# A change to a kernel

A Trainium2 kernel in raw Bass. Each change is traced through the code before it is run; then its result is given, and at the end why.

## The inputs

From the reference program:

~~~python
D_MODEL = 1024
BATCH = 1
SEQ = 1024
DEPTH = 1
CHUNK = 64
N_MIXERS = 3
N_HEADS = 16
HEAD_DIM = D_MODEL // N_HEADS
Q_BLOCK = 128
SG_CHUNK = 128
SG_WIDTH = D_MODEL
SG_GROUPS = 8
SG_GROUP_DIM = SG_WIDTH // SG_GROUPS
CONV_WIDTH = 31
D_FF = 4 * D_MODEL
N_A = (DEPTH + 2) // N_MIXERS
N_B = (DEPTH + 1) // N_MIXERS
N_C = DEPTH // N_MIXERS
EPS = 1e-6
D_MIX = D_MODEL
D_POOL = D_MIX // 4
POOL_WINDOWS = (2, 4, 8, 16)
N_POOL_GROUPS = len(POOL_WINDOWS)
POOL_GROUP = D_POOL // N_POOL_GROUPS
D_RWKV = D_MIX - D_POOL
HEAD_SIZE = 64
N_RWKV_HEADS = D_RWKV // HEAD_SIZE
D_DECAY_LORA = 64
D_AAA_LORA = 64
D_GATE_LORA = 128
D_RWKV_IN = 3 * D_RWKV + D_DECAY_LORA + D_AAA_LORA + D_GATE_LORA
D_IN = D_POOL + D_RWKV_IN
N_GROUPS = 4
EXPERTS_PER_GROUP = 8
N_EXPERTS = N_GROUPS * EXPERTS_PER_GROUP
TOP_K = 2
D_EXPERT = D_MODEL // 4
ROW_BLOCK = 128
LN_EPS = 1e-5
LNX_EPS = 64e-5
DEEPNORM_ALPHA = (2.0 * DEPTH) ** 0.25
DEEPNORM_BETA = (8.0 * DEPTH) ** -0.25
def setup_inputs(seed=0):
    out = dict(first_inputs(seed))
    for name, value in second_inputs(seed + 1).items():
        if name != "x":
            out[name + "_2"] = value
    return out
def setup_inputs(seed=0):
    import zlib
    import numpy as np
    out = dict(_drawn_inputs(seed))
    spreads = {}
    factors = {'norm_mix': 4.219,
     'fox_q_norm': 5.695,
     'fox_k_norm': 6.257,
     'a0_2': 4.622,
     'k_k_2': 23.644,
     'k_a_2': 3.193,
     'lnx_b_2': 28.92,
     'ln1_b_2': 3.768,
     'router_group_b_2': 4.998,
     'router_expert_b_2': 7.635,
     'ln2_b_2': 5.52,
     'w_up_2': 4.148,
     'lnx_g_2': 3.401}
    for name, (base, spread) in spreads.items():
        noise = np.random.default_rng([zlib.crc32(name.encode()), seed]).standard_normal(out[name].shape)
        drawn = base * np.exp(spread * noise) if base else spread * noise
        out[name] = __import__('jax').numpy.asarray(drawn.astype(out[name].dtype))
    for name, factor in factors.items():
        out[name] = (out[name] * factor).astype(out[name].dtype)
    return out
~~~

## The kernel

This version passes the check below. Parts that the changes do not touch are left out, as marked.

~~~python
from contextlib import ExitStack
import concourse.bass as bass
from concourse import mybir
F32 = mybir.dt.float32
BF16 = mybir.dt.bfloat16
I32 = mybir.dt.int32
U32 = mybir.dt.uint32
ALU = mybir.AluOpType
ACT = mybir.ActivationFunctionType
AX = mybir.AxisListType
P = 128
S = 1024
D = 1024
TT = S // P
KT = D // P
NB = 512
HEADS = 16
# ... lines 18 to 34 left out
    def sem(self, name):
        handle = self.stack.enter_context(self.nc.semaphore(f"{self.tag}_{name}"))
        USED.append(handle)
        return handle
# ... lines 39 to 52 left out
def constants(nc, scope):
    ident = scope.sb("ident", [P, P])
# ... lines 55 to 58 left out
    with Scope(nc, "cst") as c, nc.Block() as block:
# ... lines 60 to 62 left out
        def _(pool):
            nc.gpsimd.memset(ident[:], 0.0).then_inc(cleared, 1)
# ... lines 65 to 69 left out
            for m in (ident, ident16):
# ... lines 71 to 77 left out
    return ident, ones, cumul, ident16, future16
def column_sums(nc, acc, pmod, ones):
    for m in range(2 * KT):
        last = nc.tensor.matmul(pmod[:, m:m + 1], lhsT=acc[m // KT][:, (m % KT) * P:(m % KT + 1) * P],
                                rhs=ones[:, 0:1], start=True, stop=True)
# ... lines 83 to 106 left out
def stage_norm_qkv(nc, x, cols1, w_ada, w_f, b_f, w_qkv, qk_gain, main, xres, modc, cols, silu, hT, wf, fb, ss, f_rows, gates, norm, gain, ident):
# ... lines 108 to 120 left out
    with Scope(nc, "qkv") as s:
# ... lines 122 to 145 left out
        xn_act, xn_dve, turned, taken_a, taken_v = (s.sem(n) for n in "xn_act xn_dve turned taken_a taken_v".split())
# ... lines 147 to 159 left out
        def part_at(c, i, name):
            return 7 * (4 * c + i) + PARTS.index(name) + 1
# ... lines 162 to 167 left out
        with nc.Block() as block:
# ... lines 169 to 188 left out
            def _(pe):
                def product(c, i, name):
                    at = mm_at[c, i, name] - 1
                    if at >= 8:
# ... lines 193 to 195 left out
                        else:
                            pe.wait_ge(part, max(part_at(before[0], before[1], r) for r in READS[before[2]]))
# ... lines 198 to 214 left out
                def turn(r):
# ... lines 216 to 221 left out
                    for j in range(HT):
                        last = nc.tensor.transpose(ps[:, r % TB, j * P:(j + 1) * P], xn[:, half * HT + j, c * P:(c + 1) * P], ident[:])
                    last.then_inc(turned, 1)
# ... lines 225 to 246 left out
                for r in range(KT):
                    turn(r)
# ... lines 249 to 251 left out
                for r in range(KT, 2 * KT):
                    turn(r)
# ... lines 254 to 258 left out
                for j in range(4):
                    last = nc.tensor.transpose(ps[:, mod_turn_bank, j * P:(j + 1) * P], mod_rows[:, j * P:(j + 1) * P], ident[:])
# ... lines 261 to 280 left out
            def _(act):
                def squares(c, i, name):
# ... lines 283 to 285 left out
                    act.wait_ge(part, part_at(c, i, name))
# ... lines 287 to 289 left out
                def first(c, i):
                    act.wait_ge(mm, mm_at[c, i, "m1"])
                    if c or i:
                        before = (4 * c + i - 1) // 4, (4 * c + i - 1) % 4
                        act.wait_ge(part, part_at(before[0], before[1], "u2"))
                    nc.scalar.copy(first_copy, ps[:, bank_of[c, i, "m1"], 0:HN]).then_inc(taken, 1)
# ... lines 296 to 321 left out
                for r in range(0, 2 * KT, 2):
                    act.wait_ge(turned, r + 1)
                    nc.scalar.copy(hT[:, r % KT, (r // KT) * NB:(r // KT + 1) * NB], ps[:, r % TB, :]).then_inc(taken_a, 1)
                act.wait_ge(mm_mod, 1)
                nc.scalar.copy(mod_rows, ps[:, mod_bank, :]).then_inc(rows_taken, 1)
# ... lines 327 to 333 left out
                nc.scalar.copy(fparts, ps[:, 6:8, :].rearrange("p a b -> p (a b)")).then_inc(f_copied, 1)
                for c in range(CHUNKS):
                    for i in range(4):
                        first(c, i)
# ... lines 338 to 349 left out
            def _(dve):
# ... lines 351 to 374 left out
                def add(c, i, name, out, product, other):
                    dve.wait_ge(mm, mm_at[c, i, product])
                    tt(out, ps[:, bank_of[c, i, product], 0:HN], other, ALU.add).then_inc(part, 1)
# ... lines 378 to 383 left out
                def gather(c, i):
# ... lines 385 to 387 left out
                    dve.wait_ge(part, part_at(c, i, "u2"))
# ... lines 389 to 392 left out
                    dve.wait_ge(part, part_at(c, i, "u3"))
# ... lines 394 to 398 left out
                    dve.wait_ge(part, part_at(c, i, "u4"))
# ... lines 400 to 402 left out
                    dve.wait_ge(part, part_at(c, i, "c12"))
# ... lines 404 to 454 left out
                nc.vector.tensor_reduce(sel[:], ident[:].rearrange("p (g h) -> p h g", g=4)[:, 0:HEADS, :], AX.X, ALU.add
# ... lines 456 to 468 left out
                for r in range(1, 2 * KT, 2):
                    dve.wait_ge(turned, r + 1)
# ... lines 471 to 487 left out
                sum_rows(A21, A11, A21, ALU.subtract)
                column_sum(0, 2)
                column_sum(0, 3)
                dve.wait_ge(tokens, 2)
                sum_rows(S4, A12, S2, ALU.subtract)
                dve.wait_ge(mm_f, 1)
                gates_step = log_gates()
                next(gates_step)
                for c in range(CHUNKS):
                    if c == 2:
                        dve.wait_ge(f_out, 16)
                    for i in range(4):
                        gather(c, i)
                        next(gates_step, None)
                        if c == NORMED and i == 0:
                            inverse_norms()
                    if c + 1 < CHUNKS:
                        for n in range(4):
                            column_sum(c + 1, n)
                    if c + 1 == NORMED:
                        mean_squares()
                dve.wait_ge(part, 28 * CHUNKS)
            @block.gpsimd
            def _(pool):
                pool.wait_ge(set_up, 3)
                for w in range(2):
                    q = main[:, :, w * D:w * D + P].rearrange("p t (h d) -> p t h d", d=HD)
                    nc.gpsimd.tensor_tensor(q, q, norm[:, :, w * HEADS:w * HEADS + 2].unsqueeze(3).to_broadcast([P, TT, 2, HD]),
                                            ALU.mult).then_inc(staged, 1)
                pool.wait_ge(staged, 2)
ORDER = (7, 0, 6, 1, 5, 2, 4, 3)
HEAD_PAIRS = HEADS // 2
STEPS = HEAD_PAIRS * TT
class Turns:
    def __init__(self):
        self.at = {}
    def add(self, *key):
        self.at[key] = len(self.at)
    def __getitem__(self, key):
        return self.at[key]
def attention_turns():
    first = Turns()
    for r in range(4):
        first.add("qk", 0, r)
    for g in range(STEPS):
        p, pos = g // TT, g % TT
        for c in range(parts_of(g)):
# ... lines 535 to 545 stand in the diff
def parts_of(g):
    return tile_of(g) // 4 + 1
def part_at(g, c):
    return 12 * (g // TT) + sum(parts_of(j) for j in range(g % TT)) + c
def stage_attention(nc, x, xres, qkv, norm, gain, tail, f_rows, w_ada, w_o, silu, ada_acc, ident, ident16, future16):
    first = attention_turns()
    with Scope(nc, "att") as s:
        frow = s.sb("frow", [P, 2, 2, S])
        logits = [s.sb("logits_long", [P, 2, S]), s.sb("logits_short", [P, 2, NB])]
        probT = [s.sb("probT_long", [P, 2, S]), s.sb("probT_short", [P, 2, NB])]
        nmax = s.sb("nmax", [P, 4, 2, 2])
        rsum = s.sb("rsum", [P, 2, 2, 4, 2])
        rinv = s.sb("rinv", [P, 2, 2, 4, 2])
        rwide = tail[:, 2 * D:3 * D].rearrange("p (a b c) -> p a b c", a=2, b=4)
        rT = tail[:, 3 * D:3 * D + NB]
        wa = s.sb("wa", [P, 2, D])
        score = s.ps("score", [P, 4, NB])
        turn = s.ps("turn", [P, 2, NB])
        po = s.ps("po", [P, 2, NB])
        wa_in = [s.sem("wa_in0"), s.sem("wa_in1")]
        f_in = [s.sem("f_in0"), s.sem("f_in1")]
        staged = s.sem("staged")
        scored = [s.sem("scored0"), s.sem("scored1")]
        turned = [s.sem("turned0"), s.sem("turned1")]
# ... lines 570 to 581 stand in the diff
                for p in range(HEAD_PAIRS + 2):
                    if p < 2:
                        sp.dma_start(frow[:, p, :, :], f_rows[2 * p:2 * p + 2, :].partition_broadcast(P)).then_inc(f_in[p], 16)
                        continue
                    k = p - 2
                    for c in range(4):
                        n = 4 * k + c
                        if n >= 2:
                            sp.wait_ge(wa_used, n - 1)
                        sp.dma_start(wa[:, c % 2, :], w_ada[k * P:(k + 1) * P, (2 + c) * D:(3 + c) * D]).then_inc(wa_in[c % 2], 16)
                    if p == 3:
                        for half in range(2):
                            sp.dma_start(xres[:, half * TT // 2:(half + 1) * TT // 2, :],
                                         x[half * NB:(half + 1) * NB, :].rearrange("(t p) d -> p t d", p=P)).then_inc(x_back, 16)
                    sp.wait_ge(maxed, 24 * (p - 1))
                    if p < HEAD_PAIRS:
                        sp.dma_start(frow[:, p % 2, :, :], f_rows[2 * p:2 * p + 2, :].partition_broadcast(P)
                                     ).then_inc(f_in[p % 2], 16)
                    sp.dma_start(qkv[:, :, cols(1, p - 2)], w_o[p - 2]).then_inc(wo_in, 16)
                sp.wait_ge(wo_in, 16 * HEAD_PAIRS)
                sp.wait_ge(x_back, 32)
            @block.tensor
            def _(pe):
                def turn_qk(p, r):
                    if r == 0 and p:
                        pe.wait_ge(staged, 2 * p)
                    at = first["qk", p, r]
                    if at:
                        pe.wait_ge(left[0], at)
# ... lines 611 to 621 stand in the diff
                        n = min(4, i + 1 - 4 * c)
                        diagonal = c == i // 4
                        for h in range(2):
                            hp = slice(h * HD, (h + 1) * HD)
                            ins = nc.tensor.matmul(score[:, 2 * (m % 2) + h, 0:n * P].rearrange("p (a b) -> p a b", b=P),
                                                   lhsT=qkv[hp, i, cols(0, p)], rhs=qkv[hp, 4 * c:4 * c + n, cols(1, p)],
                                                   start=True, stop=not diagonal)
                            if not diagonal:
                                ins.then_inc(scored[h], 1)
                        if diagonal:
                            for h in range(2):
                                nc.tensor.matmul(score[:, 2 * (m % 2) + h, (i % 4) * P:(i % 4 + 1) * P], lhsT=ident16[:],
                                                 rhs=future16[:], start=False, stop=True).then_inc(scored[h], 1)
                def turn_p(g, c):
                    i = tile_of(g)
                    for h in range(2):
                        at = (first["p", g, c], part_at(g, c))[h]
# ... lines 639 to 644 stand in the diff
                        last.then_inc(turned[h], 1)
                def with_v(g):
                    p, pos, i = g // TT, g % TT, tile_of(g)
                    if p and pos % 4 == 0:
                        pe.wait_ge(o_left, o_lefts(p - 1, pos // 4))
                    at = slot_in_bank(i) * P
                    for j in range(i + 1):
                        if j % 4 == 0:
                            pe.wait_ge(left[0], first["p", g, j // 4] + 1)
                            pe.wait_ge(left[1], part_at(g, j // 4) + 1)
                        for h in range(2):
                            last = nc.tensor.matmul(po[h * HD:(h + 1) * HD, pos // 4, at:at + P],
                                                    lhsT=qkv[:, j, 2 * D + p * P + h * HD:2 * D + p * P + (h + 1) * HD],
                                                    rhs=probT[g % 2][:, h, j * P:(j + 1) * P], start=(j == 0), stop=(j == i))
# ... lines 659 to 687 stand in the diff
            def _(dve):
                def row_max(g, c):
                    p, i = g // TT, tile_of(g)
                    m = part_at(g, c)
                    w = min(NB, (i + 1) * P - c * NB)
                    if g % TT == 0 and c == 0:
                        dve.wait_ge(f_in[p % 2], 16 * (p // 2) + 16)
                    for h in range(2):
                        dve.wait_ge(scored[h], m + 1)
                        if g >= 2:
                            dve.wait_ge(turned[h], (first["p", g - 2, c], part_at(g - 2, c))[h] + 1)
                        if c:
                            dve.wait_ge(maxed, 2 * part_at(g, 0) + h + 1)
                        nc.vector.tensor_tensor_reduce(out=logits[g % 2][:, h, c * NB:c * NB + w],
                                                       in0=score[:, 2 * (m % 2) + h, 0:w],
                                                       in1=frow[:, p % 2, h, c * NB:c * NB + w], scale=-1.0,
                                                       scalar=nmax[:, g % 4, h, 0:1] if c else 3e38, op0=ALU.add, op1=ALU.min,
                                                       accum_out=nmax[:, g % 4, h, c:c + 1]).then_inc(maxed, 1)
                def take_p(g, c):
                    w = min(NB, (tile_of(g) + 1) * P - c * NB)
                    dve.wait_ge(turned[1], part_at(g, c) + 1)
                    if g >= 2:
                        dve.wait_ge(ov, g - 1)
                    nc.vector.tensor_copy(probT[g % 2][:, 1, c * NB:c * NB + w], turn[:, 1, 0:w]).then_inc(left[1], 1)
# ... lines 712 to 719 stand in the diff
                                                po[:, half, at * P:(at + n) * P].rearrange("p (a b) -> p a b", b=P),
                                                rT[:, at * P:(at + n) * P].rearrange("p (a b) -> p a b", b=P),
                                                ALU.mult).then_inc(o_left, 1)
                def ada(k, c):
                    n = 4 * k + c
                    dve.wait_ge(wa_in[c % 2], 16 * (n // 2) + 16)
                    if k == 0:
                        nc.vector.tensor_scalar(ada_acc[c], wa[:, c % 2, :], silu[:, 0:1], None, ALU.mult).then_inc(wa_used, 1)
                        return
                    dve.wait_ge(wa_used, n - 3)
                    nc.vector.scalar_tensor_tensor(out=ada_acc[c], in0=wa[:, c % 2, :], scalar=silu[:, k:k + 1], in1=ada_acc[c],
                                                   op0=ALU.mult, op1=ALU.add).then_inc(wa_used, 1)
                for g in range(2):
                    for c in range(parts_of(g)):
                        row_max(g, c)
                for g in range(STEPS):
                    p, pos = g // TT, g % TT
                    for c in range(parts_of(g)):
# ... lines 738 to 755 stand in the diff
            def _(act):
                def take_qk(p, r):
                    act.wait_ge(turned[0], first["qk", p, r] + 1)
                    dst = qkv[:, 4 * (r % 2):4 * (r % 2) + 4, cols(r // 2, p)]
                    src = turn[:, 0, :].rearrange("p (a b) -> p a b", b=P)
                    if r < 2:
                        nc.scalar.copy(dst, src).then_inc(left[0], 1)
                    else:
                        nc.scalar.activation(dst, src, ACT.Identity, scale=gain[:, 2:3]).then_inc(left[0], 1)
                def take_p(g, c):
                    w = min(NB, (tile_of(g) + 1) * P - c * NB)
                    act.wait_ge(turned[0], first["p", g, c] + 1)
# ... lines 768 to 778 stand in the diff
                    act.wait_ge(maxed, 2 * part_at(g, last) + h + 1)
                    nc.scalar.activation(logits[g % 2][:, h, 0:(i + 1) * P], logits[g % 2][:, h, 0:(i + 1) * P], ACT.Exp,
                                         scale=-1.0, bias=nmax[:, g % 4, h, last:last + 1],
                                         accum_out=rsum[:, p % 2, pos // 4, slot_in_bank(i), h:h + 1]).then_inc(exped, 1)
                for r in range(4):
                    take_qk(0, r)
                exps(0, 0)
                exps(0, 1)
                for g in range(STEPS):
                    p, pos = g // TT, g % TT
                    take_p(g, 0)
                    if g + 1 < STEPS:
                        exps(g + 1, 0)
                    if parts_of(g) == 2:
                        take_p(g, 1)
                    if g + 1 < STEPS:
# ... lines 795 to 805 stand in the diff
                    for w in range(2):
                        heads = slice(w * HEADS + 2 * p, w * HEADS + 2 * p + 2)
                        q = qkv[:, :, cols(w, p)].rearrange("p t (h d) -> p t h d", d=HD)
                        nc.gpsimd.tensor_tensor(q, q, norm[:, :, heads].unsqueeze(3).to_broadcast([P, TT, 2, HD]),
                                                ALU.mult).then_inc(staged, 1)
# ... lines 811 to 817 stand in the diff
                    if p + 1 < HEAD_PAIRS:
                        stage(p + 1)
                    if p:
                        widen(p - 1, 1)
                    widen(p, 0)
                widen(HEAD_PAIRS - 1, 1)
FPAIRS = FT // 2
QB = NB // 2
def finish_pass(nc, dve, C, gate, xres, t1, ended, base, copied):
    m1, m5, m6, m7, m2, m4, m3 = (C[:, i, :] for i in range(7))
    done = [0]
    def step(ins):
        done[0] += 1
        ins.then_inc(ended, 1)
        return base + done[0]
    def row(c, t, n, from_step):
        cs = slice(n * NB, (n + 1) * NB)
        dve.wait_ge(ended, from_step)
        scaled = step(nc.vector.tensor_tensor(c, c, gate[:, cs], ALU.mult))
        yield
        dve.wait_ge(ended, scaled)
        step(nc.vector.tensor_tensor(xres[:, t, cs], xres[:, t, cs], c, ALU.add))
        yield
    copied(2)
    at2 = step(nc.vector.tensor_tensor(m6, m6, m1, ALU.add))
    yield
    copied(3)
    dve.wait_ge(ended, at2)
    at3 = step(nc.vector.tensor_tensor(m7, m7, m6, ALU.add))
    yield
    at4 = step(nc.vector.tensor_tensor(m6, m6, m5, ALU.add))
    yield
    dve.wait_ge(ended, at3)
    at22 = step(nc.vector.tensor_tensor(m5, m5, m7, ALU.add))
    yield
    yield from row(m5, t1 + 1, 1, at22)
    copied(4)
    at11 = step(nc.vector.tensor_tensor(m1, m1, m2, ALU.add))
    yield
    yield from row(m1, t1, 0, at11)
    copied(5)
    at21 = step(nc.vector.tensor_tensor(m4, m4, m7, ALU.add))
    yield
    yield from row(m4, t1 + 1, 0, at21)
    copied(6)
    dve.wait_ge(ended, at4)
# ... lines 864 to 866 left out
def stage_out_mlp(nc, main, tail, early, w1, w2, w_head, xres, ada_acc, b_ada, cols, modc, gates, ones, ident):
# ... lines 868 to 872 left out
    with Scope(nc, "mlp") as s:
# ... lines 874 to 902 left out
        out_rows = [key for key in out_parts if key[1][0] == "c"]
# ... lines 904 to 913 left out
        sq_done, var_ok, root, rstd_ok, xn_done, turned, h_taken = (
            s.sem(n) for n in "sq_done var_ok root rstd_ok xn_done turned h_taken".split())
# ... lines 916 to 925 left out
        def out_row_at(q, name):
            return out_rows.index((q, name)) + 1
# ... lines 928 to 940 left out
        def part_at(n, name):
            return 7 * n + PARTS.index(name) + 1
# ... lines 943 to 950 left out
        def last_user(place):
            users = []
            for n in range(2 * FPAIRS):
                users += [(n, name) for name in PRODUCTS]
                if 1 <= n <= 4:
                    users += [("turn", 2 * (n - 1)), ("turn", 2 * (n - 1) + 1)]
# ... lines 957 to 974 left out
        with nc.Block() as block:
            @block.sync
            def _(sp):
# ... lines 978 to 1000 left out
                sp.wait_ge(turned, 2 * KT)
# ... lines 1002 to 1018 left out
            def _(pe):
# ... lines 1020 to 1040 left out
                def turn_h(half, c):
# ... lines 1042 to 1047 left out
                    else:
                        b = turn_bank(c)
                        read_before(("turn", c))
                    for j in range(4):
                        last = nc.tensor.transpose(ps[:, b, j * P:(j + 1) * P], xn[:, j, c * P:(c + 1) * P], ident[:])
                    last.then_inc(turned, 1)
                def read_before(place):
# ... lines 1055 to 1057 left out
                    if user[0] == "turn":
# ... lines 1059 to 1061 left out
                    else:
                        pe.wait_ge(part, part_at(user[0], LAST_READ[user[1]]))
# ... lines 1064 to 1123 left out
                def turn_residual(c):
                    if c == 0:
                        pe.wait_ge(ended, 30)
                        pe.wait_ge(part, part_at(2 * FPAIRS - 1, "c12"))
                    else:
                        pe.wait_ge(x_taken, c)
                    for j in range(4):
                        last = nc.tensor.transpose(ps[:, 7, j * P:(j + 1) * P], xres[:, j, c * P:(c + 1) * P], ident[:])
                    last.then_inc(x_turned, 1)
                def down_pass(g):
                    for i, name in enumerate(PRODUCTS):
# ... lines 1135 to 1137 left out
                        elif i == 0:
                            pe.wait_ge(part, part_at(last_pair - 1, "c12"))
                        elif i == 1:
                            pe.wait_ge(taken, last_pair + 1)
                        else:
                            pe.wait_ge(part, part_at(last_pair, LAST_READ[PRODUCTS[i - 1]]))
# ... lines 1144 to 1174 left out
            def _(act):
# ... lines 1176 to 1186 left out
                def scaled_rows(half):
                    act.wait_ge(rstd_ok, half + 1)
                    if half:
                        act.wait_ge(turned, KT)
                    for t in range(4 * half, 4 * half + 4):
                        nc.scalar.activation(xn[:, t % 4, :], xres[:, t, :], ACT.Identity, scale=st[:, 2, t:t + 1]).then_inc(xn_done, 1)
                def take_h(half, c):
                    act.wait_ge(turned, half * KT + c + 1)
# ... lines 1195 to 1197 left out
                def out_first(q):
# ... lines 1199 to 1201 left out
                    nc.scalar.copy(out_copy[q % 2], ps[:, out_bank(q, "m1"), :]).then_inc(out_taken, 1)
# ... lines 1203 to 1218 left out
                for half in range(2):
                    for j in range(FPAIRS):
                        n = half * FPAIRS + j
                        act.wait_ge(up, up_at(n, "m1"))
                        if n:
                            act.wait_ge(part, part_at(n - 1, "c11"))
                        nc.scalar.copy(first_copy, ps[:, bank(n, "m1"), 0:QB]).then_inc(taken, 1)
# ... lines 1226 to 1230 left out
                    for g in range(2 * half, 2 * half + 2):
                        if g == 2:
                            for c in range(KT):
                                act.wait_ge(x_turned, c + 1)
                                nc.scalar.copy(hT[:, c, NB:2 * NB], ps[:, 7, :]).then_inc(x_taken, 1)
                        for i in range(7):
                            act.wait_ge(whole, 7 * g + i + 1)
                            nc.scalar.copy(copies[g][:, i, :], ps[:, i, :]).then_inc(copied, 1)
                act.wait_ge(copied, 7 * PASSES)
            @block.vector
            def _(dve):
# ... lines 1242 to 1271 left out
                def add(n, name, out, product, other):
                    dve.wait_ge(up, up_at(n, product))
                    nc.vector.tensor_tensor(out, ps[:, bank(n, product), 0:QB], other, ALU.add).then_inc(part, 1)
                def square(n, f, b, c, name):
                    dve.wait_ge(part, part_at(n, name))
                    nc.vector.scalar_tensor_tensor(out=hidden(f)[:, b:b + QB], in0=c, scalar=0.0, in1=c, op0=ALU.max,
                                                   op1=ALU.mult).then_inc(squared, 1)
                def gather(n, j):
                    dve.wait_ge(taken, n + 1)
                    add(n, "u2", u2, "m6", first_copy)
                    dve.wait_ge(part, part_at(n, "u2"))
                    add(n, "u3", u3, "m7", u2)
                    add(n, "u4", u4, "m5", u2)
                    dve.wait_ge(part, part_at(n, "u3"))
# ... lines 1286 to 1427 left out
                dve.wait_ge(added, len(out_rows))
# ... lines 1429 to 1463 left out
        self.sem, self.names = sem, names.split()
# ... lines 1465 to 1475 left out
def stage_pool(nc, main, tail, early, head_cols, pool_w, inv_count, lora_in, gate, xres, y_dram, ident, pre, A):
    PAD = 16
    LORA, POOLED = (3, 2), (1, 0)
    GROUP_ORDER = LORA + POOLED
    with Scope(nc, "pool") as s:
# ... lines 1481 to 1498 left out
        with nc.Block() as block:
# ... lines 1500 to 1521 left out
            def _(pe):
# ... lines 1523 to 1541 left out
                for c in range(KT):
                    if c >= 4:
                        pe.wait_ge(x_taken, c - 3)
                    for j in range(4):
                        last = nc.tensor.transpose(ps[:, 4 + c % 4, j * P:(j + 1) * P], xres[:, 4 + j, c * P:(c + 1) * P], ident[:])
# ... lines 1547 to 1553 left out
            def _(act):
                def take(half, n):
                    act.wait_ge(mm, place(half, n) + 1)
                    nc.scalar.copy(z[:, n, PAD + half * NB:PAD + (half + 1) * NB], ps[:, place(half, n), :]).then_inc(copied, 1)
# ... lines 1558 to 1564 left out
                for c in range(KT):
                    act.wait_ge(x_turned, c + 1)
                    nc.scalar.copy(xT[:, c, 0:NB], ps[:, 4 + c % 4, :]).then_inc(x_taken, 1)
# ... lines 1568 to 1582 left out
            def _(dve):
# ... lines 1584 to 1595 left out
                def pool_sums(half, n):
# ... lines 1597 to 1608 left out
                    first = PAD if half == 0 else 0
# ... lines 1610 to 1612 left out
                    lo = half * NB + first
# ... lines 1614 to 1630 left out
def stage_rwkv(nc, ps, main, tail, early, pre, w_rkv, lora_up, ln_rows, lora_in, w_mix, ident):
# ... lines 1632 to 1637 left out
    with Scope(nc, "rwkv") as s:
# ... lines 1639 to 1662 left out
        TX = tail[:, 256:512].rearrange("p (u c) -> p u c", u=4)
        XS = tail[:, 512:768].rearrange("p (u c) -> p u c", u=4)
# ... lines 1665 to 1687 left out
        pe_w = Steps(s.sem("pe_win"), "turn ak_v x1 t1 x2 bonus t2 " +
# ... lines 1689 to 1725 left out
        with nc.Block() as block:
# ... lines 1727 to 1743 left out
            def _(pe):
                A_BANK, B_BANK = 6, 7
                def body(q, col, new_pair, prev, win, nxt):
# ... lines 1747 to 1796 left out
                    if win:
                        wait(pe, dve_a, q, "R")
                        wait(pe, dve_w, y, "st3")
                        for w in range(2):
                            for n, src in enumerate((AR[:, q % 2, 0, w * P:(w + 1) * P], KB[:, w, 1, :], KB[:, w, 0, :],
                                                     V[:, w * P:(w + 1) * P])):
                                last = nc.tensor.transpose(ps[:, w, n * P:(n + 1) * P], src, ident[:])
# ... lines 1804 to 1829 left out
                    def between(l):
# ... lines 1831 to 1846 left out
                        if l == 5:
                            if prev:
# ... lines 1849 to 1853 left out
                                for w in range(2):
                                    last = nc.tensor.transpose(ps[:, 5, w * P:(w + 1) * P], YN[:, w, :, :].rearrange("p h d -> p (h d)"),
                                                               ident[:])
# ... lines 1857 to 2009 left out
            def _(act):
                def body(q, col, new_pair, prev, win, nxt):
# ... lines 2012 to 2015 left out
                    def copy(steps, dst, src):
                        nc.scalar.copy(dst, src).then_inc(steps.sem, 1)
                    def bank(b):
                        return ps[:, b, 0:UT]
                    def x_out(l):
                        if win:
# ... lines 2022 to 2024 left out
                            copy(act_w, XS[:].rearrange("p (h w) t -> p h (w t)", h=2), ps[:, 2:4, 0:2 * WIN])
# ... lines 2026 to 2030 left out
                    if win:
                        wait(act, pe_w, q, "turn")
                        wait(act, pool_w, y, "bv")
                        copy(act_w, tm[:, :, 1:3, :], ps[:, 0:2, 2 * P:4 * P].rearrange("p w (a b) -> p w a b", a=2))
                        copy(act_w, AW[:, 0:2, 0, :], ps[:, 0:2, 0:HS])
                        for e in range(2):
                            copy(act_w, AW[rows(1 - e), 2:4, 0, :], ps[rows(e), 0:2, HS:P])
# ... lines 2038 to 2042 left out
                        for e in range(2):
                            copy(act_w, TX[rows(1 - e), 2:4, :], XS[rows(e), 2:4, :])
                    if nxt:
                        wait(act, pe_a, u, "k")
                        copy(act_a, Z[:, 1, 1:], bank(7))
                        copy(act_a, mixed(u), ps[:, 7, UT:2 * UT])
                    if win:
                        wait(act, pe_w, q, "ak_v")
                        copy(act_w, AW[:].rearrange("p (h w) a d -> p h w a d", h=2)[:, :, :, 1, :],
# ... lines 2052 to 2070 left out
                    if nxt:
                        wait(act, pe_a, u, "r")
                        copy(act_a, Z[:, 0, 1:], bank(6))
# ... lines 2074 to 2080 left out
                    if nxt:
                        wait(act, pe_a, u, "v")
                        copy(act_a, Z[:, 2, 1:], bank(7))
                    if win:
                        for w in range(2):
                            wait(act, pe_w, q, f"gh{w}")
                            copy(act_w, GH[:].rearrange("p (h w) a d -> p h w (a d)", w=2)[:, :, w, :],
                                 ps[:, 4 - 2 * w:6 - 2 * w, 0:P])
                        wait(act, pe_w, q, "z")
                        copy(act_w, ZT[:].rearrange("p (w e) d -> p w e d", e=HALVES),
                             ps[:, 0:HALVES, 0:2 * HS].rearrange("p e (w d) -> p w e d", w=2))
                        for w in range(2):
                            wait(act, pe_w, q, ("y_half", "y")[w])
                            copy(act_w, Y[:, w, :, :], ps[:, 6:8, 0:HS])
# ... lines 2095 to 2120 left out
            def _(dve):
                tt, ts, stt = nc.vector.tensor_tensor, nc.vector.tensor_scalar, nc.vector.scalar_tensor_tensor
                copy, rec, put = nc.vector.tensor_copy, nc.vector.reciprocal, nc.vector.copy_predicated
# ... lines 2124 to 2130 left out
                def body(q, col, new_pair, prev, win, nxt):
# ... lines 2132 to 2173 left out
                    first = (TX[:, 0:2, :], XS[:, 2:4, :])
                    for h in range(2):
                        window("gb3", tt, first[h], GM[:, h, :, 0, :], level[0].unsqueeze(1).to_broadcast([P, 2, WIN]), ALU.mult)
                    for h in range(2):
                        window(f"ab{h}", tt, first[h], first[h], same_place.unsqueeze(1).to_broadcast([P, 2, WIN]), ALU.add)
# ... lines 2179 to 2194 left out
                    make("lm", copy, ends[:, 1:NW + 1], windows(LM)[:, :, WIN - 1])
                    make("ends", tt, fac_log[:], ends[:, 0:NW], windows(L)[:, :, MID], ALU.add)
                    make("fac", copy, ends[:, 0:1], ends[:, NW:NW + 1])
# ... lines 2198 to 2211 left out
                    window(None, copy, bon[:].rearrange("p w h -> p h w"), ps[:, 0:2, 0:2])
# ... lines 2213 to 2234 left out
                    get(pe_w, q, "turn", win)
# ... lines 2236 to 2257 left out
                    make("v", copy, Z[:, :, 0:1], Z[:, :, UT:UT + 1])
# ... lines 2259 to 2269 left out
                    make(None, copy, fac_in[:], fac_exp[:, 1:NW])
# ... lines 2271 to 2301 left out
class Routing:
    def __init__(self, scope):
# ... lines 2304 to 2315 left out
        self.pos = scope.sb("pos", [P, 2, TT])
def stage_mix_route(nc, ps, mixT, ws, rows, hres, h_dram, w_router, b_router, counts_in, tok_of_row, routing, w_gu, w_d, gu, dn,
                    ones, cumul, ident):
# ... lines 2319 to 2321 left out
    row, oh, ei, pos = routing.row, routing.oh, routing.ei, routing.pos
    with Scope(nc, "mixr") as s:
# ... lines 2324 to 2341 left out
        turned, taken, logit, lg_taken, both_ready, counted, pos_taken, total = (
            s.sem(n) for n in "turned taken logit lg_taken both_ready counted pos_taken total".split())
# ... lines 2344 to 2348 left out
        with nc.Block() as block:
# ... lines 2350 to 2363 left out
            def _(pe):
# ... lines 2365 to 2369 left out
                def turn(t):
# ... lines 2371 to 2373 left out
                    for k in range(KT):
                        last = nc.tensor.transpose(ps[:, 4 + k // 4, (k % 4) * P:(k % 4 + 1) * P],
                                                   hres[:, t, k * P:(k + 1) * P], ident[:])
                    last.then_inc(turned, 1)
# ... lines 2378 to 2406 left out
                for t in range(1, TT):
# ... lines 2408 to 2411 left out
                    turn(t - 1)
# ... lines 2413 to 2420 left out
                turn(TT - 1)
# ... lines 2422 to 2428 left out
            def _(act):
                def take(t):
                    act.wait_ge(turned, t + 1)
                    if t >= 2:
                        act.wait_ge(logit, t - 1)
                    for c in range(2):
                        nc.scalar.copy(hT[:, t % 2, 4 * c:4 * c + 4, :],
# ... lines 2436 to 2450 left out
            def _(dve):
# ... lines 2452 to 2491 left out
                def find_slot(t):
# ... lines 2493 to 2500 left out
                    for c in range(2):
                        ttr(out=e32[:], in0=oh[:, c, t, :], in1=ps[:, 7, t * EXPERTS:(t + 1) * EXPERTS], scale=1.0, scalar=-1.0,
                            op0=ALU.mult, op1=ALU.add, accum_out=pos[:, c, t:t + 1]).then_inc(pos_taken, 1)
# ... lines 2504 to 2506 left out
                    for c in range(2):
                        ts(slot[:, c, t % 2, :], iota_p, pos[:, c, t:t + 1], None, ALU.is_equal).then_inc(slotted_half, 1)
# ... lines 2509 to 2532 left out
def stage_experts_combine(nc, h_dram, w_gu, w_d, gu, dn, xg, over, tok_of_row, routing, y_dram, room, rows, diag, hres, dest, wgt, ln_rows,
                          out_rows, ident):
    NW = 4
    RING = 4
    with Scope(nc, "ex") as s:
# ... lines 2538 to 2554 left out
        px, pg, ph, py = (ps[:, 2 * n:2 * n + 2, :] for n in range(4))
# ... lines 2556 to 2564 left out
        oh, ei, pos, place = routing.oh, routing.ei, routing.pos, routing.place
# ... lines 2566 to 2577 left out
        with nc.Block() as block:
            @block.sync
            def _(sp):
# ... lines 2581 to 2614 left out
                for t in range(TT):
                    sp.wait_ge(ready, t + 1)
                    sp.dma_start(out_rows[t * P:(t + 1) * P, :], hres[:, t, :]).then_inc(stored, 16)
# ... lines 2618 to 2667 left out
            def _(pe):
                def turn_x(ring, b, n):
                    for k in range(KT):
                        last = nc.tensor.transpose(px[:, k // 4, (k % 4) * P:(k % 4 + 1) * P], xg[:, n, k * P:(k + 1) * P],
                                                   ident[:])
# ... lines 2673 to 2678 left out
                def turn_h(ring, b, n):
                    for j in range(2):
                        last = nc.tensor.transpose(ph[:, n % 2, j * P:(j + 1) * P], hid[:, n % 2, j * P:(j + 1) * P], ident[:])
# ... lines 2682 to 2688 left out
                def p_turn_x(b, n, turn):
                    pe.wait_ge(x_in[n], 16 * turn)
                    pe.wait_ge(pipe.x_taken, b + 1)
                    turn_x(pipe, b, n)
                def p_up(b, n, turn):
                    pe.wait_ge(w_in[n], 32 * turn)
# ... lines 2695 to 2764 left out
            def _(act):
                def take_x(ring, b, n):
                    nc.scalar.copy(xT[:, n % 2, :, :].rearrange("p a b -> p (a b)"),
# ... lines 2768 to 2770 left out
                def take_y(ring, b, n):
                    nc.scalar.copy(y[:, n % 2, NB:], py[:, 1, :]).then_inc(ring.y_taken_a, 1)
# ... lines 2773 to 2780 left out
                def p_take_y(b, n, turn):
                    act.wait_ge(pipe.downed, b + 3)
                    act.wait_ge(y_out[n % 2], 16 * turn)
# ... lines 2784 to 2821 left out
            def _(dve):
# ... lines 2823 to 2838 left out
                def p_take_y(b, n, turn):
                    dve.wait_ge(pipe.downed, b + 3)
                    dve.wait_ge(y_out[n % 2], 16 * turn)
# ... lines 2842 to 2865 left out
                done(tt(past, flat(pos[:]).unsqueeze(2).to_broadcast([P, 2 * TT, MAX_MORE]),
                        limits.unsqueeze(1).to_broadcast([P, 2 * TT, MAX_MORE]), ALU.is_ge))
                done(red(flat(turns[:]), past, AX.X, ALU.add))
                stt(out=place[:], in0=turns[:], scalar=-float(P), in1=pos[:], op0=ALU.mult, op1=ALU.add).then_inc(place_known, 1)
# ... lines 2870 to 2899 left out
                for t in range(TT):
                    for c in range(2):
                        nc.vector.tensor_scalar(diag[:, c, t, :], ident[:], wgt[:, c, t:t + 1], None, ALU.mult).then_inc(weighed, 1)
# ... lines 2903 to 2954 left out
def first_program(nc, A, scope, xres, f_rows, consts):
    ident, ones, cumul, ident16, future16 = consts
# ... lines 2957 to 2964 left out
    with Scope(nc, "h1") as h:
        hT = h.sb("hT", [P, KT, S])
        wf, fb = h.sb("wf", [P, KT, P // 4]), h.sb("fb", [HEADS, 1])
        stage_norm_qkv(nc, A["x"], A["cols1"], A["w_ada"], A["w_f"], A["b_f"], A["w_qkv"], A["qk_gain"], main, xres, modc, cols, silu, hT,
                       wf, fb, ss, f_rows, gates, norm[:], gain, ident)
    tail = scope.sb("tail", [P, 7 * NB])
    ada_acc = [gates[:, 0, :], tail[:, 0:D], tail[:, D:2 * D], gates[:, 1, :]]
    stage_attention(nc, A["x"], xres, main, norm, gain, tail, f_rows, A["w_ada"], A["w_o"], silu, ada_acc, ident, ident16, future16)
    early = scope.sb("early", [P, 8 * NB])
    stage_out_mlp(nc, main, tail, early[:], A["w1"], A["w2"], A["w_head"], xres, ada_acc, A["b_ada"], cols, modc, gates, ones, ident)
    return main, tail, early[:], gates, norm[:]
def second_program(nc, A, scope, main, tail, early, gates, norm, xres, h_dram, y_dram, out_rows, consts):
    ident, ones, cumul = consts[:3]
    with Scope(nc, "mixing") as x:
        with Scope(nc, "pre") as p:
            pre = Early(p, norm.rearrange("p t h -> p (t h)")[:, 0:PAIRS * WPAIRS * NPAR])
            stage_pool(nc, main, tail, early, A["head_cols"], A["pool_w"], A["inv_count"], gates, gates[:, 1, :], xres, y_dram, ident, pre, A)
            ps = x.ps("ps", [P, 8, NB])
            stage_rwkv(nc, ps, main, tail, early, pre, A["w_rkv"], A["lora_up"], A["ln1"], gates, A["w_mix"], ident)
# ... lines 2984 to 2991 left out
        stage_mix_route(nc, ps, main[:, :, 0:D], main[:, :, D:2 * D], gates, xres, h_dram, A["w_router"], A["b_router"], A["counts"],
                        tok_of_row, routing, A["w_gu"], A["w_d"], gu, dn, ones, cumul, ident)
    diag = tail[:, 0:2 * D].rearrange("p (c t n) -> p c t n", c=2, t=TT)
    stage_experts_combine(nc, h_dram, A["w_gu"], A["w_d"], gu, dn, main[:, 4:8, 0:D], over, tok_of_row, routing, y_dram,
                          main[:, :, 2 * D:3 * D], gates, diag, xres, dest, wgt, A["ln2"], out_rows, ident)
# ... lines 2997 to 3093 left out
~~~

## The check

Each version is built for the chip and then run in the instruction-level simulator with its race detector on. The run must end, and the outputs must be finite and agree with the reference within bounds. A version can fail by a data race, a semaphore race, a deadlock, NaN or inf, wrong values, a read of memory that it has not written, or a refusal by the build. The simulator fills memory that was never written with NaN and refuses most reads of bytes that still belong to an earlier tile.

## Change 1, to the kernel above

~~~diff
--- before.py
+++ after.py
@@ -535,11 +535,6 @@
             first.add("p", g, c)
         if 2 <= pos < 6 and p + 1 < HEAD_PAIRS:
             first.add("qk", p + 1, pos - 2)
-        if pos == 2 and p:
-            first.add("r", p - 1, 1)
-        if pos == 6:
-            first.add("r", p, 0)
-    first.add("r", HEAD_PAIRS - 1, 1)
     return first
 def tile_of(g):
     return ORDER[g % TT]
@@ -570,12 +565,18 @@
         left = [s.sem("left0"), s.sem("left1")]
         maxed, exped, ov, o_left, inverted, spread = (s.sem(n) for n in "maxed exped ov o_left inverted spread".split())
         wa_used, wo_in, x_back = s.sem("wa_used"), s.sem("wo_in"), s.sem("x_back")
+        r_turned, r_left = s.sem("r_turned"), s.sem("r_left")
         def slot_in_bank(i):
             return {0: 0, 1: 1, 6: 2, 7: 3, 2: 0, 3: 1, 4: 2, 5: 3}[i]
         def cols(w, p):
             return slice(w * D + p * P, w * D + (p + 1) * P)
         def o_lefts(p, half):
             return 3 * p + (2 if half == 0 else 3)
+        def r_at(p, half):
+            return 2 * p + half
+        def r_before(g):
+            p, pos = g // TT, g % TT
+            return r_at(p, 0) if pos < 4 else r_at(p - 1, 1) + 1
         with nc.Block() as block:
             @block.sync
             def _(sp):
@@ -611,11 +612,11 @@
                     for j in range(4):
                         last = nc.tensor.transpose(turn[:, 0, j * P:(j + 1) * P], qkv[:, 4 * (r % 2) + j, cols(r // 2, p)], ident[:])
                     last.then_inc(turned[0], 1)
-                def scores(g):
+                def scores(g, parts):
                     p, i = g // TT, tile_of(g)
-                    if g % TT == 0:
+                    if g % TT == 0 and 0 in parts:
                         pe.wait_ge(left[0], first["qk", p, 3] + 1)
-                    for c in range(parts_of(g)):
+                    for c in parts:
                         m = part_at(g, c)
                         if m >= 2:
                             pe.wait_ge(maxed, 2 * m - 2)
@@ -639,6 +640,8 @@
                         pe.wait_ge(exped, 2 * g + h + 1)
                         if at:
                             pe.wait_ge(left[h], at)
+                        if h and c == 0 and r_before(g):
+                            pe.wait_ge(r_left, r_before(g))
                         for j in range(4 * c, min(4 * c + 4, i + 1)):
                             last = nc.tensor.transpose(turn[:, h, (j % 4) * P:(j % 4 + 1) * P],
                                                        logits[g % 2][:, h, j * P:(j + 1) * P], ident[:])
@@ -659,29 +662,28 @@
                     last.then_inc(ov, 1)
                 def turn_r(p, half):
                     pe.wait_ge(spread, 2 * p + half + 1)
-                    pe.wait_ge(left[0], first["r", p, half])
+                    pe.wait_ge(left[1], part_at(min(TT * p + (7 if half == 0 else 11), STEPS - 1), 0) + 1)
                     for n in range(4):
-                        last = nc.tensor.transpose(turn[:, 0, n * P:(n + 1) * P], rwide[:, half, n, :], ident[:])
-                    last.then_inc(turned[0], 1)
+                        last = nc.tensor.transpose(turn[:, 1, n * P:(n + 1) * P], rwide[:, half, n, :], ident[:])
+                    last.then_inc(r_turned, 1)
                 for r in range(4):
                     turn_qk(0, r)
-                scores(0)
-                scores(1)
+                scores(0, range(parts_of(0)))
+                scores(1, range(parts_of(1)))
                 for g in range(STEPS):
                     p, pos = g // TT, g % TT
-                    turn_p(g, 0)
-                    if g + 2 < STEPS:
-                        scores(g + 2)
-                    if parts_of(g) == 2:
-                        turn_p(g, 1)
+                    for c in range(parts_of(g)):
+                        turn_p(g, c)
+                        if g + 2 < STEPS:
+                            scores(g + 2, (c,))
                     if 2 <= pos < 6 and p + 1 < HEAD_PAIRS:
                         turn_qk(p + 1, pos - 2)
+                    if pos == 3 and p:
+                        turn_r(p - 1, 1)
+                    if pos == 7:
+                        turn_r(p, 0)
                     if g:
                         with_v(g - 1)
-                    if pos == 2 and p:
-                        turn_r(p - 1, 1)
-                    if pos == 6:
-                        turn_r(p, 0)
                 with_v(STEPS - 1)
                 turn_r(HEAD_PAIRS - 1, 1)
             @block.vector
@@ -712,8 +714,13 @@
                 def invert(p, half):
                     dve.wait_ge(exped, 2 * (TT * p + 4 * half + 3) + 2)
                     nc.vector.reciprocal(rinv[:, p % 2, half, :, :], rsum[:, p % 2, half, :, :]).then_inc(inverted, 1)
+                def take_r(p, half):
+                    dve.wait_ge(r_turned, r_at(p, half) + 1)
+                    if p or half:
+                        dve.wait_ge(o_left, o_lefts(p, 0) if half else o_lefts(p - 1, 1))
+                    nc.vector.tensor_copy(rT, turn[:, 1, :]).then_inc(r_left, 1)
                 def out_rows(p, half):
-                    dve.wait_ge(left[0], first["r", p, half] + 1)
+                    dve.wait_ge(r_left, r_at(p, half) + 1)
                     dve.wait_ge(ov, TT * p + 4 * half + 4)
                     for t0, n, at in (((0, 2, 0), (6, 2, 2)) if half == 0 else ((2, 4, 0),)):
                         nc.vector.tensor_tensor(qkv[:, t0:t0 + n, cols(0, p)],
@@ -738,18 +745,21 @@
                         take_p(g, c)
                         if g + 2 < STEPS:
                             row_max(g + 2, c)
+                    if pos == 3 and p:
+                        take_r(p - 1, 1)
+                        out_rows(p - 1, 1)
+                    if pos == 7:
+                        take_r(p, 0)
+                        out_rows(p, 0)
                     if pos % 2:
                         ada(p, pos // 2)
                     if pos == 1 and p:
                         invert(p - 1, 1)
-                    if pos == 2 and p:
-                        out_rows(p - 1, 1)
                     if pos == 5:
                         invert(p, 0)
-                    if pos == 6:
-                        out_rows(p, 0)
                 dve.wait_ge(wa_used, 32)
                 invert(HEAD_PAIRS - 1, 1)
+                take_r(HEAD_PAIRS - 1, 1)
                 out_rows(HEAD_PAIRS - 1, 1)
                 dve.wait_ge(o_left, o_lefts(HEAD_PAIRS - 1, 1))
             @block.scalar
@@ -768,11 +778,6 @@
                     if g >= 2:
                         act.wait_ge(ov, g - 1)
                     nc.scalar.copy(probT[g % 2][:, 0, c * NB:c * NB + w], turn[:, 0, 0:w]).then_inc(left[0], 1)
-                def take_r(p, half):
-                    act.wait_ge(turned[0], first["r", p, half] + 1)
-                    if p or half:
-                        act.wait_ge(o_left, o_lefts(p, 0) if half else o_lefts(p - 1, 1))
-                    nc.scalar.copy(rT, turn[:, 0, :]).then_inc(left[0], 1)
                 def exps(g, h):
                     p, pos, i = g // TT, g % TT, tile_of(g)
                     last = parts_of(g) - 1
@@ -795,11 +800,6 @@
                         exps(g + 1, 1)
                     if 2 <= pos < 6 and p + 1 < HEAD_PAIRS:
                         take_qk(p + 1, pos - 2)
-                    if pos == 2 and p:
-                        take_r(p - 1, 1)
-                    if pos == 6:
-                        take_r(p, 0)
-                take_r(HEAD_PAIRS - 1, 1)
             @block.gpsimd
             def _(pool):
                 def stage(p):
@@ -811,7 +811,7 @@
                 def widen(p, half):
                     pool.wait_ge(inverted, 2 * p + half + 1)
                     if p:
-                        pool.wait_ge(turned[0], first["r", p - 1, half] + 1)
+                        pool.wait_ge(r_turned, r_at(p - 1, half) + 1)
                     nc.gpsimd.tensor_copy(rwide[:, half, :, :].rearrange("p n (h d) -> p n h d", d=HD),
                                           rinv[:, p % 2, half, :, :].unsqueeze(3).to_broadcast([P, 4, 2, HD])).then_inc(spread, 1)
                 for p in range(HEAD_PAIRS):
~~~

### Trace

1. Hunks in the diff's order.
- `attention_turns`: the three `first.add("r", ...)` entries go, so every later index in `first` shifts. This touches waits on `left[0]` and `turned[0]`.
- New semaphores `r_turned` and `r_left`, and helpers `r_at` and `r_before`.
- `scores(g, parts)`: the part loop takes an argument. This touches `score` banks 0 to 3, `maxed` and `scored`.
- `turn_p`: adds `if h and c == 0 and r_before(g): pe.wait_ge(r_left, r_before(g))`.
- `turn_r`: target moves from `turn[:, 0]` to `turn[:, 1]`. It waits on `left[1]` and increments `r_turned`.
- PE loop: `scores` is interleaved per part, and `turn_r` sits at `pos` 3 and 7, ahead of `with_v(g - 1)`.
- DVE: gains `take_r`; `out_rows` waits on `r_left`; both run at `pos` 3 and 7.
- ACT: loses `take_r` and its three calls.
- Pool: `widen` waits on `r_turned`.

2. Indices of `first`. With the "r" entries gone, `turned[0]` is raised by `turn_qk` and the h = 0 side of `turn_p`, and `left[0]` by `take_qk` and ACT `take_p`. PE order at g is p(g,0), p(g,1), qk; ACT takes them in the same order. Does a stale "r" lookup remain? `turn_r`, `out_rows` and `widen` were all rewritten, and ACT's `take_r` is removed. The count matches on both sides; this closes.

3. Interleaved scores. `ORDER = (7, 0, 6, 1, 5, 2, 4, 3)` gives part counts 2,1,2,1,2,1,2,1, total 12, so g and g + 2 always have equal counts and `scores(g + 2, (c,))` covers every part. Part numbers: g=0 has 0 and 1, g=1 has 2, g=2 has 3 and 4. At g=0, `scores(2, (0,))` has m=3 and waits `maxed` 4; `scores(2, (1,))` has m=4 and waits 6. DVE's opening loop over g = 0, 1 reaches 6 with parts 0, 1 and 2, whose scores PE issued before its loop. DVE then does `take_p(0,0)`, `row_max(2,0)`, `take_p(0,1)`, `row_max(2,1)`, needing `scored` 4 then 5 in the order PE now gives. For m, bank pair m % 2 is reused only after `maxed` 2m − 2, which counts both heads of part m − 2. No cycle and no bank conflict here.

4. The `0 in parts` guard. For g=8, scores are issued at g=6; part 0 waits `left[0] >= first["qk", 1, 3] + 1`, and that turn was issued at g=5. Part 1 follows on the same queue behind the wait. This closes.

5. First `turn_r`, at g=7. It waits `spread` 1 and `left[1] >= part_at(7, 0) + 1` = 12. `spread` 1 comes from `widen(0, 0)` after `invert(0, 0)`, issued by DVE at g=5 on `exped` 8. `left[1]` 12 comes from DVE `take_p(7, 0)`, which needs `turned[1]` 12 (issued just before on PE) and `ov` 6, raised by `with_v(5)` at PE step 6. DVE's `row_max(9, 0)` needs `scored` 15 (part 14), which PE issues at g=7 before `turn_r`. So `turn_r(0,0)` runs, `r_turned` becomes 1, and `take_r(0,0)` copies PSUM bank 1 to `rT` on VectorE, a legal fp32 PSUM read by the Trainium skill's PSUM page. `r_left` becomes 1. `out_rows(0,0)` waits `r_left` 1 and `ov` 4, and proceeds.

6. Next turn into bank 1, at g=8. Which value does the new wait ask for? `r_before(8)`: p=1, pos=0, so it returns `r_at(1, 0)` = 2·1 + 0 = 2. The wait is `pe.wait_ge(r_left, 2)` before the h=1 transposes of `turn_p(8, 0)`. How many turns of r precede it? PE has issued `turn_r(0,0)` at g=7; `turn_r(0,1)` comes under `if pos == 3 and p`, at g=11. The value available is therefore 1.

7. Could `r_left` reach 2 otherwise? Its only increment is in DVE `take_r`. The second call is `take_r(0, 1)` at DVE's g=11, which waits `r_turned >= r_at(0, 1) + 1` = 2. The second `r_turned` increment belongs to `turn_r(0, 1)`, which PE issues after `turn_p(11, 0)`, three steps behind the blocked wait. DVE itself stops at g=8: `take_p(8, 0)` needs `turned[1] >= part_at(8, 0) + 1` = 13, which the blocked transposes would raise. ACT can copy head 0 of g=8, but neither it nor Pool increments `r_left`. PE waits for DVE, and DVE waits for PE. Following the numbers leaves a cycle.

8. Is the other arm of `r_before` affected? For pos ≥ 4, `r_at(p - 1, 1) + 1` = 2p. At g=12 this is 2, and r(0,0) and r(0,1) would both precede it, so that arm is right. For p=0 both arms give 0 and the guard skips. The arm for pos < 4 asks 2p where only 2p − 1 exist, so it asks for the turn that the same four positions have yet to make. The first trip hit is g=8.

9. Remaining places, briefly. For the final turns, `turn_r(7, 1)` waits `left[1] >= part_at(63, 0) + 1` = 96 and `spread` 16. It has no direct wait for `take_r(7, 0)`. However, DVE waits `r_left` 15 in `out_rows(7, 0)` before `invert(7, 1)`, which leads through `inverted` 16 to `spread` 16, so bank 1 is ordered. `rT` reuse in `take_r` waits `o_left` at the previous half's total. `widen` rewrites `rwide[:, half]` only after the matching `r_turned`. Each of these closes in code past the stall.

10. Weighing. One fault stands: the pos < 4 arm of `r_before` is one too high from p=1 on. It depends on program order and counts alone, so every schedule meets it at g=8. No data race or semaphore race was found in the steps before it: the semaphores `r_left` and `r_turned` each have one incrementing engine. The forecast is a deadlock: PE waits for `r_left` 2 while it stands at 1, and DVE waits for `turned[1]` 13.

Verdict before the run: it deadlocks (chance of passing: 3 in 100).

### Result

The version deadlocked.

~~~text
DeadlockException: Deadlock detected!
simulate(): machine quiescent with 22 timeline(s) still parked — deadlock:
  Core 0: DVE waits for PE, PE waits for DVE.
  The program has branches, so an instruction said to be still to come may never run.
  Core 0: DVE is stuck at I-5119 (EventSemaphore, just before kernel.py:713): att_turned1 (Sem167) is 12 and must be >= 13. PE I-2818 (Matmult, kernel.py:646) would add 1, but comes 3 instructions after I-2815, where PE is stuck; 83 more instructions would add to it.
  Core 0: PE is stuck at I-2815 (Matmult, kernel.py:646): att_r_left (Sem180) is 1 and must be >= 2. DVE I-5183 (TensorCopy, kernel.py:721) would add 1, but comes 52 instructions after I-5119, where DVE is stuck; 14 m
~~~

## Trying a fix

Steps 6 to 8 found this fault: at g=8 `r_before` asks PE for `att_r_left` 2 while it is 1, and DVE waits for `att_turned1` 13. For `pos < 4` the repair must count 2p - 1 issued turns, and zero for p=0.

~~~diff
--- before.py
+++ after.py
@@ -577,5 +577,5 @@
         def r_before(g):
             p, pos = g // TT, g % TT
-            return r_at(p, 0) if pos < 4 else r_at(p - 1, 1) + 1
+            return max(r_at(p, 0) - 1, 0) if pos < 4 else r_at(p - 1, 1) + 1
         with nc.Block() as block:
             @block.sync
~~~

At g=8 the wait becomes 1, reached by `take_r(0, 0)` at g=7; at g=12 it stays 2, reached at g=11. The same counts recur for each pair, and `max` keeps p=0 from asking for -1. Bank 1 is still refilled only after its copy. Buffers and increments are unchanged. The remaining risk is a later fault that the stall hid, perhaps in the moved `rT` copy or an omitted line, but the printed waits close. Chance of passing: 88 in 100.

The patched version passed the check.

The pass confirms that the cycle at g = 8 is gone and that no later fault hidden by the stall shows in the simulator; the patched version was not run on a chip. The patch cures the fault: each wait asks for exactly the turns of r already issued, so bank 1 keeps its guard. It gives up no part of the change and adds no order beyond that guard. The printed code shows no other place to mend.

## Why change 1 failed

The rule is arithmetic from the code: a queue must not wait for an increment whose source it issues only later. Before the change the turns of r were entries in `first`, numbered in issue order with the other users of bank 0, so the wait on `left[0]` asked only for earlier copies. A chip would hang too: the Trainium skill's "Debugging Trainium Hangs" names unsatisfiable semaphore waits as a cause.

The trace in hindsight. The forecast was right. Steps 6 and 7 decided it, and the message gives the same values. Step 8 correctly cleared the pos ≥ 4 arm, whose value 2p the repair leaves unchanged. Recounting gives the same totals: `left[1]` 12 for the first turn, `scored` 15 for `row_max(9, 0)`, and `left[1]` 96 and `spread` 16 for the last turn. The patched version agrees, in the simulator's check, with step 9's finding that `turn_r(7, 1)` is ordered without a direct wait.

To carry over. When a buffer's hand-over gets its own counting semaphore inside a software-pipelined loop, count at the first trip past the pipeline's start how many increments the waiting queue has already enabled, and compare that with the value the helper returns for each branch.
